# A change to a kernel

A Trainium2 kernel in Tile for eight cores. Each change is traced through the code before it is run; then its result is given, and at the end why.

## The inputs

From the reference program:

~~~python
D_MODEL = 2048
BATCH = 1
SEQ = 512
DEPTH = 1
D_MIX = D_MODEL
D_SGU = D_MIX // 2
D_NA = D_MIX - D_SGU
SGU_CHUNK = 128
SGU_GROUP = 128
SGU_GROUPS = D_SGU // SGU_GROUP
NA_HEAD_DIM = 64
NA_HEADS = D_NA // NA_HEAD_DIM
GRID_W = 64
NA_KH_MAX = 8
NA_KW = 16
NA_QC = 16
NA_KC = NA_QC + NA_KW
IN_SPLITS = (D_SGU, 2 * D_SGU, 3 * D_SGU, 3 * D_SGU + D_NA, 3 * D_SGU + 2 * D_NA, 3 * D_SGU + 3 * D_NA)
D_IN = 3 * D_SGU + 4 * D_NA
DEEPNORM_ALPHA = (2 * DEPTH) ** 0.25
DEEPNORM_BETA = (8 * DEPTH) ** -0.25
ADA_SCALE = 0.1
LN_EPS = 1e-5
kernel_name = "hybrid_sgu_natten_deepnorm_adaln"
_first_inputs = setup_float32
_narrow_inputs = setup_float32
_drawn_inputs = setup_float32
def setup_float32(seed: int = 0) -> dict:
    key = jax.random.key(0)
    ks = jax.random.split(key, 14)
    f32 = jnp.float32
    n = lambda k, s: jax.random.normal(k, s, f32)
    return {
        "x": n(ks[0], (BATCH, SEQ, D_MODEL)),
        "c": n(ks[1], (BATCH, D_MODEL)),
        "w_ada": n(ks[2], (DEPTH, D_MODEL, 3 * D_MODEL)) * (D_MODEL ** -0.5) * ADA_SCALE,
        "b_ada": n(ks[3], (DEPTH, 3 * D_MODEL)) * 0.01,
        "w_in": n(ks[4], (DEPTH, D_MODEL, D_IN)) * (D_MODEL ** -0.5),
        "sgu_norm_g": 1.0 + 0.02 * n(ks[5], (DEPTH, D_SGU)),
        "sgu_norm_b": 0.02 * n(ks[6], (DEPTH, D_SGU)),
        "w_spatial": n(ks[7], (DEPTH, SGU_GROUPS, SGU_CHUNK, SGU_CHUNK)) * (SGU_CHUNK ** -0.5),
        "b_spatial": 1.0 + 0.02 * n(ks[8], (DEPTH, SGU_GROUPS, SGU_CHUNK)),
        "rpb": 0.1 * n(ks[9], (DEPTH, NA_HEADS, 2 * NA_KH_MAX - 1, 2 * NA_KW - 1)),
        "w_out": n(ks[10], (DEPTH, D_MIX, D_MODEL)) * (D_MIX ** -0.5) * DEEPNORM_BETA,
        "ln_g": 1.0 + 0.02 * n(ks[11], (DEPTH, D_MODEL)),
        "ln_b": 0.02 * n(ks[12], (DEPTH, D_MODEL)),
    }
def setup_float32(seed=0):
    import zlib
    import numpy as np
    out = dict(_first_inputs(seed))
    spreads = {}
    factors = {'b_ada': 8.0,
     'sgu_norm_g': 8.0,
     'sgu_norm_b': 8.0,
     'b_spatial': 8.0,
     'rpb': 8.0,
     'ln_g': 2.905,
     'ln_b': 2.906}
    for name, (base, spread) in spreads.items():
        noise = np.random.default_rng([zlib.crc32(name.encode()), seed]).standard_normal(out[name].shape)
        drawn = base * np.exp(spread * noise) if base else spread * noise
        out[name] = __import__('jax').numpy.asarray(drawn.astype(out[name].dtype))
    for name, factor in factors.items():
        out[name] = (out[name] * factor).astype(out[name].dtype)
    return out
def setup_float32(seed=0):
    out = dict(_narrow_inputs(seed))
    wider = {'sgu_norm_g': 5.23,
     'sgu_norm_b': 5.03,
     'b_spatial': 5.85,
     'rpb': 4.42,
     'ln_g': 3.27,
     'ln_b': 3.27}
    for name, times in wider.items():
        mean = out[name].mean()
        out[name] = (mean + times * (out[name] - mean)).astype(out[name].dtype)
    return out
def setup_float32(seed=0):
    import zlib
    import numpy as np
    out = dict(_drawn_inputs(seed))
    spreads = {}
    factors = {}
    for name, (base, spread) in spreads.items():
        noise = np.random.default_rng([zlib.crc32(name.encode()), seed]).standard_normal(out[name].shape)
        drawn = base * np.exp(spread * noise) if base else spread * noise
        out[name] = __import__('jax').numpy.asarray(drawn.astype(out[name].dtype))
    for name, factor in factors.items():
        out[name] = (out[name] * factor).astype(out[name].dtype)
    return out
def setup_inputs():
    return {k: jnp.asarray(v).astype(jnp.bfloat16) for k, v in setup_float32(0).items()}
~~~

## The kernel

This version passes the check below. Lines that stand in the diff are not repeated here, as marked.

~~~python
import ml_dtypes
# ... lines 2 to 7 stand in the diff
ALU = mybir.AluOpType
AX = mybir.AxisListType
ALL = [list(range(8))]
NT = 512
KT = 16
ALPHA = 2.0 ** 0.25
EPS = 1e-5
BAND = (0, 64, 192, 256)
def input_shard_spec():
    eight = ("core_a", "core_b", "hbm")
    return {
        "x": (None, eight, None),
        "sgu_norm_g": (None, eight),
        "sgu_norm_b": (None, eight),
        "w_spatial": (None, eight, None, None),
        "b_spatial": (None, eight, None),
        "rpb": (None, eight, None, None),
        "w_out": (None, None, eight),
        "ln_g": (None, eight),
        "ln_b": (None, eight),
    }
def _window_mask():
    m = np.zeros((128, 3, 32), np.float32)
    for p in range(128):
        qc = (p // 64) * 8 + 7 - p % 8
        for t, (q0, band) in enumerate(((0, 0), (16, 8), (48, 32))):
            start = min(max(q0 + qc - 8, 0), 48)
            for kc in range(32):
                col = band + kc
                if not (start <= col < start + 16):
                    m[p, t, kc] = 1e30
    return m.reshape(128, 96).astype(ml_dtypes.bfloat16)
def _pair_mean():
    m = np.zeros((128, 128), np.float32)
    for p in range(128):
        m[p, p % 64] = m[p, 64 + p % 64] = 0.5
    return m
def kernel(tc, ins, outs):
    nc = tc.nc
    out = outs[0]
    x = ins["x"][0]
    w_ada = ins["w_ada"][0]
    w_in = ins["w_in"][0]
    w_out = ins["w_out"][0]
    b_ada = ins["b_ada"]
    ident_d = nc.inline_tensor(np.eye(128, dtype=np.float32).astype(ml_dtypes.bfloat16), name="ident_c")
    mask_d = nc.inline_tensor(_window_mask(), name="mask_c")
    pair_d = nc.inline_tensor(_pair_mean(), name="pair_c")
    rpb_pad = nc.dram_tensor("rpb_pad", [1024], BF)
    rpb_exp = nc.dram_tensor("rpb_exp", [2, 16, 15, 48], BF)
    with (
        tc.sbuf_pool(name="sb", bufs=1) as sb,
        tc.psum_pool(name="ps", bufs=1) as ps,
    ):
# ... lines 62 to 128 stand in the diff
    mv = sb.tile([128, 2], F32, name="xmv")
    nc.vector.bn_aggr(out=mv[:], in_=st[:].rearrange("p a b -> p (a b)"))
# ... lines 131 to 136 stand in the diff
    nc.vector.scalar_tensor_tensor(out=nv[:], in0=xm[:, 0:1], scalar=xm[:, 0:1], in1=xm[:, 1:2], op0=ALU.mult, op1=ALU.subtract)
    ve = sb.tile([128, 1], F32, name="ve")
# ... lines 139 to 150 stand in the diff
                nc.tensor.matmul(pa[:, jj:jj + 1], lhsT=ada_sb[q][:, t, 128 * jj:128 * jj + 128], rhs=sc[:, 16 + t:17 + t], start=t == 0, stop=t == 7, skip_group_check=True)
# ... lines 152 to 157 stand in the diff
        sh = sb.tile([128, 2, 2], F32, name=f"sh_{q}")
        nc.vector.tensor_tensor(out=sh[:], in0=mv4[:, :, 0, 0, :], in1=mv4[:, :, 0, 1, :], op=ALU.add)
        hq = sb.tile([128, 4, 64], BF, name=f"hq{q}")
        for i in range(4):
            kt = 4 * q + i
            src = xT[:, kt % 8, kt // 8, :]
            a, b = s1[:, i // 2, i % 2:i % 2 + 1], sh[:, i // 2, i % 2:i % 2 + 1]
            if i % 2:
                nc.scalar.activation(hq[:, i, :], src, ACT.Identity, scale=a, bias=b)
            else:
                nc.vector.tensor_scalar(out=hq[:, i, :], in0=src, scalar1=a, scalar2=b, op0=ALU.mult, op1=ALU.add)
# ... lines 169 to 218 stand in the diff
    def blocked(ap):
        return ap.rearrange("p (c r x) -> p c r x", r=8, c=8)
    qT = sb.tile([128, NT], BF, name="qT")
    kTt = sb.tile([128, NT], BF, name="kTt")
    vbT = sb.tile([128, NT], BF, name="vbT")
# ... lines 224 to 284 stand in the diff
        nc.vector.bn_stats(out=vst[:, n, :], in_=gv[:, n, :])
        nc.vector.bn_aggr(out=vmv[:, n, :], in_=vst[:, n, :])
# ... lines 287 to 299 stand in the diff
    b2 = sb.tile([128, 128], F32, name="b2")
# ... lines 301 to 373 stand in the diff
~~~

## The check

Each version is built for the chip and then run in the instruction-level simulator with its race detector on. The run must end, and the outputs must be finite and agree with the reference within bounds. A version can fail by a data race, a semaphore race, a deadlock, NaN or inf, wrong values, a read of memory that it has not written, or a refusal by the build. The simulator fills memory that was never written with NaN and refuses most reads of bytes that still belong to an earlier tile. Tile gives a tile its slot at its first write; tiles of one tag take their slots in the order in which the code first writes them, while other ready work may be reordered; a deadlock over slots is found when the kernel is built.

## Change 1, to the kernel above

~~~diff
--- before.py
+++ after.py
@@ -2,6 +2,8 @@
 import numpy as np
 import concourse.bass as bass
 from concourse import mybir
+from concourse.libnrt import PhysicalAddress
+from concourse.replica_groups import get_dma_mask_from_physical, logical_to_physical_core_id
 F32 = mybir.dt.float32
 BF = mybir.dt.bfloat16
 ACT = mybir.ActivationFunctionType
@@ -62,67 +64,101 @@
         mod = [sb.tile([128, 8, 2], F32, name=f"mod{q}") for q in range(4)]
         hall = [sb.tile([128, 8, 256], BF, name=f"hall{q}") for q in range(4)]
         xr_all = sb.tile([64, 8, 256], BF, name="xr_all")
-        ya_all = sb.tile([128, 8, NT], BF, name="ya_all")
-        yb_all = [sb.tile([128, 8, 128], BF, name=f"yb_all{t}") for t in range(4)]
+        yb_all = sb.tile([128, 8, NT], BF, name="yb_all")
+        ya_all = [sb.tile([128, 8, 128], BF, name=f"ya_all{t}") for t in range(4)]
         zall = [sb.tile([128, 8, 6], F32, name=f"zall{t}") for t in range(4)]
         oall = [sb.tile([128, 8, 256], BF, name=f"oall{t}") for t in range(4)]
-        landing = [*mod, *hall, xr_all, ya_all, *yb_all, *zall, *oall]
+        landing = [*mod, *hall, xr_all, *ya_all, yb_all, *zall, *oall]
         with tc.collective(replica_groups=ALL, shared_outs=[t[:] for t in landing], sems=len(landing)) as cc:
             slot = {id(t): cc.sems[i] for i, t in enumerate(landing)}
+            def deliver(parts):
+                for arm in tc.SwitchCoreId([mybir.EngineType.Pool], n=512):
+                    rank = arm.logical % 8
+                    first = arm.logical - rank
+                    pa = PhysicalAddress.from_phys(logical_to_physical_core_id(first, arm.node_id_4, trn_type="TRN2"), node_id=arm.node_id_4)
+                    mask = get_dma_mask_from_physical(arm.pa.phys, pa.phys)
+                    for dst, src in parts:
+                        cc.remote_dma(dst[:, rank, :], src, remote_sem=slot[id(dst)], pid=pa.pnc, routing_id=pa.rid, dma_engine_mask=mask)
+                    if rank == 0:
+                        for dst, src in parts:
+                            total = sum(
+                                get_dma_mask_from_physical(logical_to_physical_core_id(first + r, arm.node_id_4, trn_type="TRN2"), pa.phys).bit_count()
+                                for r in range(8)
+                            )
+                            cc.wait_inc(slot[id(dst)], total, acquire=[dst[:]])
             def gather(dst, src, **how):
                 how = how or {"repeat": "R p f -> S p R f"}
                 n = cc.remote_dma_broadcast_einops(dst[:], src, remote_sem=slot[id(dst)], **how)
                 cc.wait_inc(slot[id(dst)], n, acquire=[dst[:]])
                 return cc.last_trigger
-            _body(tc, nc, sb, ps, gather, ins, out, x, w_ada, w_in, w_out, b_ada, ident_d, mask_d, pair_d,
+            _body(tc, nc, sb, ps, gather, deliver, ins, out, x, w_ada, w_in, w_out, b_ada, ident_d, mask_d, pair_d,
                   rpb_pad, rpb_exp, mod, hall, xr_all, ya_all, yb_all, zall, oall)
-def _body(tc, nc, sb, ps, gather, ins, out, x, w_ada, w_in, w_out, b_ada, ident_d, mask_d, pair_d,
+def _body(tc, nc, sb, ps, gather, deliver, ins, out, x, w_ada, w_in, w_out, b_ada, ident_d, mask_d, pair_d,
           rpb_pad, rpb_exp, mod, hall, xr_all, ya_all, yb_all, zall, oall):
+    E = mybir.EngineType
+    with tc.manual_schedule(engines={E.PE, E.Activation, E.DVE, E.Pool, E.SP}):
+        _front(tc, nc, sb, ps, gather, deliver, ins, out, x, w_ada, w_in, w_out, b_ada, ident_d, mask_d, pair_d,
+               rpb_pad, rpb_exp, mod, hall, xr_all, ya_all, yb_all, zall, oall)
+def _front(tc, nc, sb, ps, gather, deliver, ins, out, x, w_ada, w_in, w_out, b_ada, ident_d, mask_d, pair_d,
+           rpb_pad, rpb_exp, mod, hall, xr_all, ya_all, yb_all, zall, oall):
+    paced = []
+    def load(dst, src, ns):
+        ins = nc.sync.dma_start(out=dst, in_=src)
+        ahead = 0
+        for j in range(len(paced) - 1, -1, -1):
+            if ahead >= 2600:
+                tc.add_manual_dep(ins.ins, paced[j][0].ins.name, mybir.DependencyInfo(mybir.DependencyClass.Sync, mybir.DependencyReason.DATA), reason="pace")
+                break
+            ahead += paced[j][1]
+        paced.append((ins, ns))
+    def row(ap):
+        return ap.rearrange("(o f) -> o f", o=1)
     xs = sb.tile([128, 1024], BF, name="xs")
     nc.scalar.dma_start(out=xs[0:64, :], in_=x[:, 0:1024])
     nc.sync.dma_start(out=xs[64:128, :], in_=x[:, 1024:2048])
     pid = nc.sync.partition_id()
     pair, half = pid // 2, pid % 2
     comp, kp = pair % 2, pair // 2
-    c_sb = sb.tile([128, 24], BF, name="c_sb")
-    c_v = ins["c"][0].rearrange("(p t) -> p t", p=128)
-    nc.sync.dma_start(out=c_sb[:, 16:24], in_=c_v[:, bass.ds(half * 8, 8)])
-    nc.scalar.dma_start(out=c_sb[:, 0:16], in_=c_v)
-    pairm = sb.tile([128, 128], F32, name="pairm")
-    nc.scalar.dma_start(out=pairm[:], in_=pair_d[:, :])
-    ident = sb.tile([128, 128], BF, name="ident")
-    nc.scalar.dma_start(out=ident[:], in_=ident_d[:, :])
     ada_v = w_ada.rearrange("(p t) c -> p t c", p=128)
     ada_sb = [sb.tile([128, 8, 256], BF, name=f"ada{q}") for q in range(4)]
     acol = comp * 2048 + kp * 256
     bada = sb.tile([128, 4, 2], BF, name="bada")
     def load_ada(q):
-        return nc.sync.dma_start(out=ada_sb[q][:], in_=ada_v[:, bass.ds(half * 8, 8), bass.ds(acol + q * 512, 256)])
+        load(ada_sb[q][:], ada_v[:, bass.ds(half * 8, 8), bass.ds(acol + q * 512, 256)], 1560)
     w_v = w_in.rearrange("(t p) c -> p t c", p=128)
     SEG = {"u": 0, "v": 1, "za": 2, "q": 3, "k": 4, "vb": 5, "zb": 6}
     w_sb = {s: sb.tile([128, KT, 128], BF, name=f"w_{s}") for s in SEG}
     def load_w(s, lo, hi):
-        nc.sync.dma_start(out=w_sb[s][:, lo:hi, :], in_=w_v[:, lo:hi, bass.ds(pid * 128 + SEG[s] * 1024, 128)])
+        load(w_sb[s][:, lo:hi, :], w_v[:, lo:hi, bass.ds(pid * 128 + SEG[s] * 1024, 128)], 182 * (hi - lo))
     load_ada(0)
+    pairm = sb.tile([128, 128], F32, name="pairm")
+    nc.scalar.dma_start(out=pairm[:], in_=pair_d[:, :])
+    ident = sb.tile([128, 128], BF, name="ident")
+    nc.scalar.dma_start(out=ident[:], in_=ident_d[:, :])
+    c_sb = sb.tile([128, 24], BF, name="c_sb")
+    c_v = ins["c"][0].rearrange("(p t) -> p t", p=128)
+    nc.scalar.dma_start(out=c_sb[:, 0:16], in_=c_v)
+    nc.sync.dma_start(out=c_sb[:, 16:24], in_=c_v[:, bass.ds(half * 8, 8)])
+    load_ada(1)
     for q in range(4):
         nc.sync.dma_start(out=bada[:, q, :], in_=b_ada[0, bass.ds(acol + q * 512, 256)].rearrange("(j p) -> p j", j=2))
-    load_ada(1)
     FIRST = ("q", "k", "vb", "v")
     for q in range(4):
         for s in FIRST:
             load_w(s, 4 * q, 4 * q + 4)
         if q < 2:
             load_ada(q + 2)
+    zeros = sb.tile([1, 64], BF, name="zeros")
+    nc.gpsimd.memset(zeros[:], 0.0)
+    nc.gpsimd.dma_start(out=row(rpb_pad[32:962]), in_=row(ins["rpb"][0].rearrange("h a b -> (h a b)")))
+    nc.gpsimd.dma_start(out=row(rpb_pad[0:32]), in_=zeros[:, 0:32])
+    nc.gpsimd.dma_start(out=row(rpb_pad[962:1024]), in_=zeros[:, 0:62])
     mhalf = sb.tile([128, 4], F32, name="mhalf")
     nc.vector.memset(mhalf[:], -0.5)
     ones = sb.tile([128, 128], BF, name="ones")
     nc.vector.memset(ones[:], 1.0)
-    tc_ = sb.tile([128, 24], F32, name="tanh_c")
-    nc.scalar.activation(tc_[:], c_sb[:], ACT.Tanh, scale=0.5)
-    sc_f = sb.tile([128, 24], F32, name="sc_f")
-    nc.vector.scalar_tensor_tensor(out=sc_f[:], in0=tc_[:], scalar=1.0, in1=c_sb[:], op0=ALU.add, op1=ALU.mult)
-    sc = sb.tile([128, 24], BF, name="sc")
-    nc.vector.tensor_scalar(out=sc[:], in0=sc_f[:], scalar1=0.5, scalar2=None, op0=ALU.mult)
+    eps_t = sb.tile([128, 1], F32, name="eps_t")
+    nc.vector.memset(eps_t[:], EPS / (ALPHA * ALPHA))
     st = sb.tile([128, 2, 6], F32, name="xst")
     for j in range(2):
         nc.vector.bn_stats(out=st[:, j, :], in_=xs[:, 512 * j:512 * j + 512])
@@ -131,6 +167,12 @@
     nc.vector.scalar_tensor_tensor(out=mv[:, 1:2], in0=mv[:, 0:1], scalar=mv[:, 0:1], in1=mv[:, 1:2], op0=ALU.mult, op1=ALU.add)
     pm = ps.tile([128, 2], F32, name="pm", tag="s", bufs=2)
     nc.tensor.matmul(pm[:], lhsT=pairm[:], rhs=mv[:], start=True, stop=True)
+    tc_ = sb.tile([128, 24], F32, name="tanh_c")
+    nc.scalar.activation(tc_[:], c_sb[:], ACT.Tanh, scale=0.5)
+    sc_f = sb.tile([128, 24], F32, name="sc_f")
+    nc.vector.scalar_tensor_tensor(out=sc_f[:], in0=tc_[:], scalar=1.0, in1=c_sb[:], op0=ALU.add, op1=ALU.mult)
+    sc = sb.tile([128, 24], BF, name="sc")
+    nc.vector.tensor_scalar(out=sc[:], in0=sc_f[:], scalar1=0.5, scalar2=None, op0=ALU.mult)
     xm = sb.tile([128, 2], F32, name="xm")
     nc.vector.tensor_copy(xm[:], pm[:])
     nv = sb.tile([128, 1], F32, name="nv")
@@ -139,12 +181,7 @@
     nc.vector.tensor_scalar(out=ve[:], in0=nv[:], scalar1=-1.0, scalar2=EPS, op0=ALU.mult, op1=ALU.add)
     xrs = sb.tile([128, 1], F32, name="xrs")
     nc.gpsimd.tensor_tensor(out=xrs[:], in0=ve[:], in1=mhalf[:, 0:1], op=ALU.pow)
-    xh = sb.tile([128, 1024], BF, name="xh")
-    nc.vector.tensor_scalar(out=xh[:], in0=xs[:], scalar1=xm[:, 0:1], scalar2=xrs[:], op0=ALU.subtract, op1=ALU.mult)
-    xT = ps.tile([128, 8, 2, 64], BF, name="xT", tag="t", bufs=2)
-    for j in range(8):
-        nc.tensor.transpose(xT[:, j, :, :].rearrange("p a b -> p (a b)"), xh[:, 128 * j:128 * j + 128], ident[:])
-    for q in range(4):
+    def modulation(q):
         pa = ps.tile([128, 2], F32, name="pa", tag="s", bufs=2)
         for jj in range(2):
             for t in range(8):
@@ -152,6 +189,13 @@
         mine = sb.tile([128, 2], F32, name=f"mod_mine{q}")
         nc.vector.scalar_tensor_tensor(out=mine[:], in0=bada[:, q, :], scalar=0.5, in1=pa[:], op0=ALU.mult, op1=ALU.add)
         gather(mod[q], mine[:])
+    modulation(0)
+    xh = sb.tile([128, 1024], BF, name="xh")
+    nc.vector.tensor_scalar(out=xh[:], in0=xs[:], scalar1=xm[:, 0:1], scalar2=xrs[:], op0=ALU.subtract, op1=ALU.mult)
+    xT = ps.tile([128, 8, 2, 64], BF, name="xT", tag="t", bufs=2)
+    for j in range(8):
+        nc.tensor.transpose(xT[:, j, :, :].rearrange("p a b -> p (a b)"), xh[:, 128 * j:128 * j + 128], ident[:])
+    def modulate(q):
         mv4 = mod[q][:].rearrange("p (k c h) j -> p k c h j", k=2, c=2)
         s1 = sb.tile([128, 2, 2], F32, name=f"s1_{q}")
         nc.vector.scalar_tensor_tensor(out=s1[:], in0=mv4[:, :, 1, 0, :], scalar=1.0, in1=mv4[:, :, 1, 1, :], op0=ALU.add, op1=ALU.add)
@@ -169,50 +213,71 @@
         gather(hall[q], hq[:].rearrange("p k t -> p (k t)"))
     def hT(kt):
         return hall[kt // 4][:, :, 64 * (kt % 4):64 * (kt % 4) + 64]
-    zeros = sb.tile([1, 64], BF, name="zeros")
-    nc.gpsimd.memset(zeros[:], 0.0)
-    nc.gpsimd.dma_start(out=rpb_pad[0:32].rearrange("(o f) -> o f", o=1), in_=zeros[:, 0:32])
-    nc.gpsimd.dma_start(out=rpb_pad[962:1024].rearrange("(o f) -> o f", o=1), in_=zeros[:, 0:62])
-    nc.gpsimd.dma_start(out=rpb_pad[32:962].rearrange("(o f) -> o f", o=1), in_=ins["rpb"][0].rearrange("h a b -> (h a b)").rearrange("(o f) -> o f", o=1))
+    acc = {s: ps.tile([128, NT], F32, name=f"p{s}", tag="acc", bufs=4) for s in FIRST}
+    def first(q, segs):
+        for s in segs:
+            for kt in range(4 * q, 4 * q + 4):
+                nc.tensor.matmul(acc[s][:], lhsT=w_sb[s][:, kt, :], rhs=hT(kt), start=kt == 0, stop=kt == KT - 1)
+    mask = sb.tile([128, 3, 32], BF, name="mask")
+    nc.scalar.dma_start(out=mask[:], in_=mask_d[:, :].rearrange("p (t c) -> p t c", t=3))
+    wsp = sb.tile([128, 128], BF, name="wsp")
+    nc.scalar.dma_start(out=wsp[:], in_=ins["w_spatial"][0, 0])
+    modulate(0)
+    modulation(1)
     wide = [sb.tile([128, 8, 48], BF, name=f"wide{h}") for h in range(2)]
     for h in range(2):
         nc.gpsimd.dma_start(out=rpb_exp[h], in_=bass.AP(tensor=rpb_pad, offset=32 + h * 465 - 16, ap=[[1, 16], [31, 15], [1, 48]]))
+    modulate(1)
+    first(0, ("q", "k"))
+    modulation(2)
+    first(0, ("vb", "v"))
+    modulate(2)
+    for h in range(2):
         for b in range(2):
             src = bass.AP(tensor=rpb_exp, offset=(h * 16 + 8 * (1 - b)) * 720, ap=[[48, 8], [720, 8], [1, 384]])
             nc.gpsimd.dma_start(out=wide[h][64 * b:64 * b + 64], in_=src)
-    mask = sb.tile([128, 3, 32], BF, name="mask")
-    nc.gpsimd.dma_start(out=mask[:], in_=mask_d[:, :].rearrange("p (t c) -> p t c", t=3))
-    wsp = sb.tile([128, 128], BF, name="wsp")
-    nc.gpsimd.dma_start(out=wsp[:], in_=ins["w_spatial"][0, 0])
+    first(1, ("q",))
+    modulation(3)
+    first(1, ("k", "vb", "v"))
+    modulate(3)
     bsp = sb.tile([1, 128], BF, name="bsp")
     nc.gpsimd.dma_start(out=bsp[:], in_=ins["b_spatial"][0])
     sg = sb.tile([128, 1], BF, name="sg")
     nc.gpsimd.dma_start(out=sg[:], in_=ins["sgu_norm_g"][0].rearrange("(p o) -> p o", o=1))
     sbb = sb.tile([128, 128], BF, name="sbb")
     nc.gpsimd.dma_start(out=sbb[:], in_=ins["sgu_norm_b"][0:1, :].broadcast_to([128, 128]))
+    lng = sb.tile([128, 256], BF, name="lng")
+    nc.gpsimd.dma_start(out=lng[:], in_=ins["ln_g"][0:1, :].broadcast_to([128, 256]))
+    lnb = sb.tile([128, 256], BF, name="lnb")
+    nc.gpsimd.dma_start(out=lnb[:], in_=ins["ln_b"][0:1, :].broadcast_to([128, 256]))
     load_w("u", 0, 8)
     load_w("u", 8, 16)
+    load_w("zb", 0, 8)
+    load_w("zb", 8, 16)
+    gate_sb = sb.tile([128, KT, 256], BF, name="gate")
+    bgate = sb.tile([128, 2], BF, name="bgate")
+    nc.sync.dma_start(out=bgate[:], in_=b_ada[0, bass.ds(pid * 256 + 4096, 256)].rearrange("(j p) -> p j", j=2))
+    for i in range(2):
+        load(gate_sb[:, 8 * i:8 * i + 8, :], ada_v[:, 8 * i:8 * i + 8, bass.ds(pid * 256 + 4096, 256)], 1560)
     load_w("za", 0, 8)
     load_w("za", 8, 16)
-    gate_sb = sb.tile([128, KT, 256], BF, name="gate")
-    nc.sync.dma_start(out=gate_sb[:], in_=ada_v[:, :, bass.ds(pid * 256 + 4096, 256)])
-    bgate = sb.tile([128, 2], BF, name="bgate")
-    nc.sync.dma_start(out=bgate[:], in_=b_ada[0, bass.ds(pid * 256 + 4096, 256)].rearrange("(j p) -> p j", j=2))
-    load_w("zb", 0, 8)
-    load_w("zb", 8, 16)
     wo_sb = sb.tile([128, KT, 256], BF, name="wo")
-    nc.sync.dma_start(out=wo_sb[:], in_=w_out.rearrange("(t p) c -> p t c", p=128))
+    wo_v = w_out.rearrange("(t p) c -> p t c", p=128)
+    for i in (1, 0):
+        load(wo_sb[:, 8 * i:8 * i + 8, :], wo_v[:, 8 * i:8 * i + 8, :], 1560)
     x64 = sb.tile([64, 8, 256], BF, name="x64")
     nc.sync.dma_start(out=x64[:], in_=x.rearrange("t (s f) -> t s f", s=8))
-    gather(xr_all, x64[:], rearrange="R p S f -> S p R f")
-    lng = sb.tile([128, 256], BF, name="lng")
-    nc.sync.dma_start(out=lng[:], in_=ins["ln_g"][0:1, :].broadcast_to([128, 256]))
-    lnb = sb.tile([128, 256], BF, name="lnb")
-    nc.sync.dma_start(out=lnb[:], in_=ins["ln_b"][0:1, :].broadcast_to([128, 256]))
-    acc = {s: ps.tile([128, NT], F32, name=f"p{s}", tag="acc", bufs=4) for s in FIRST}
-    for kt in range(KT):
-        for s in FIRST:
-            nc.tensor.matmul(acc[s][:], lhsT=w_sb[s][:, kt, :], rhs=hT(kt), start=kt == 0, stop=kt == KT - 1)
+    first(2, FIRST)
+    bm = sb.tile([128, 2, 3, 256], BF, name="bm")
+    for h in range(2):
+        for t, off in enumerate((16, 8, 0)):
+            nc.vector.tensor_tensor(
+                out=bm[:, h, t, :].rearrange("p (k r x) -> p k r x", k=4, r=8),
+                in0=mask[:, t, :].rearrange("p (k o x) -> p k o x", k=4, o=1).broadcast_to([128, 4, 8, 8]),
+                in1=wide[h][:, :, off:off + 32].rearrange("p r (k x) -> p k r x", k=4),
+                op=ALU.subtract,
+            )
+    first(3, FIRST)
     pq, pk, pvb, pv = (acc[s] for s in FIRST)
     def blocks(ap):
         return ap.rearrange("p (r c x) -> p c r x", r=8, c=8)
@@ -224,61 +289,96 @@
     nc.scalar.activation(blocked(qT[:])[:, :, ::-1, ::-1], blocks(pq[:]), ACT.Copy, scale=-0.125)
     nc.vector.tensor_copy(blocked(kTt[:]), blocks(pk[:]))
     nc.scalar.activation(blocked(vbT[:]), blocks(pvb[:]), ACT.Copy, scale=0.5)
+    vb = sb.tile([128, 7, 128], BF, name="vb")
+    gvT = sb.tile([128, NT], BF, name="gvT")
+    patt = ps.tile([128, NT], F32, name="patt", tag="acc", bufs=4)
+    UNITS = ((0, 0), (0, 1), (1, 0), (1, 1))
+    s_ps, s_sb, mx, p_sb, sm, pT = {}, {}, {}, {}, {}, {}
+    def scores(n):
+        pr, h = UNITS[n]
+        s_ps[n] = ps.tile([128, 2, 256], F32, name="s_ps", tag="s", bufs=2)
+        s_sb[n] = sb.tile([128, 2, 256], F32, name="s_sb", tag="s_sb", bufs=2)
+        mx[n] = sb.tile([128, 2], F32, name="mx", tag="mx", bufs=2)
+        p_sb[n] = sb.tile([128, 2, 256], BF, name="p_sb", tag="p_sb", bufs=2)
+        sm[n] = sb.tile([128, 2], F32, name="sm", tag="sm", bufs=2)
+        for i in range(2):
+            cb = 2 * pr + i
+            nc.tensor.matmul(s_ps[n][:, i, :], lhsT=qT[64 * h:64 * h + 64, 128 * cb:128 * cb + 128], rhs=kTt[64 * h:64 * h + 64, BAND[cb]:BAND[cb] + 256], start=True, stop=True, skip_group_check=True)
+        for i in range(2):
+            t = (0, 1, 1, 2)[2 * pr + i]
+            nc.vector.tensor_tensor_reduce(out=s_sb[n][:, i, :], in0=s_ps[n][:, i, :], in1=bm[:, h, t, :], scale=1.0, scalar=3e38, op0=ALU.add, op1=ALU.min, accum_out=mx[n][:, i:i + 1])
+            nc.scalar.activation(p_sb[n][:, i, :], s_sb[n][:, i, :], ACT.Exp, scale=-1.0, bias=mx[n][:, i:i + 1], accum_out=sm[n][:, i:i + 1])
+    def normalise(n):
+        rsm = sb.tile([128, 2], F32, name="rsm", tag="rsm", bufs=2)
+        nc.vector.reciprocal(rsm[:], sm[n][:])
+        for i in range(2):
+            nc.vector.tensor_scalar(out=p_sb[n][:, i, :], in0=p_sb[n][:, i, :], scalar1=rsm[:, i:i + 1], scalar2=None, op0=ALU.mult)
+    def turn(n):
+        tp = ps.tile([128, 4, 128], BF, name="tpp", tag="t", bufs=2)
+        for i in range(2):
+            for j in range(2):
+                nc.tensor.transpose(tp[:, 2 * i + j, :], p_sb[n][:, i, 128 * j:128 * j + 128], ident[:])
+        pT[n] = sb.tile([128, 4, 128], BF, name="pT", tag="pT", bufs=2)
+        nc.scalar.copy(pT[n][:], tp[:])
+    def values(n):
+        pr, h = UNITS[n]
+        for i in range(2):
+            cb = 2 * pr + i
+            for j in range(2):
+                nc.tensor.matmul(patt[64 * h:64 * h + 64, 128 * cb:128 * cb + 128], lhsT=vb[:, BAND[cb] // 64 + 2 * j, 64 * h:64 * h + 64], rhs=pT[n][:, 2 * i + j, :], start=j == 0, stop=j == 1, skip_group_check=True)
+    def project(dst, s, lo, hi):
+        for kt in range(lo, hi):
+            nc.tensor.matmul(dst[:], lhsT=w_sb[s][:, kt, :], rhs=hT(kt), start=kt == 0, stop=kt == KT - 1)
+    scores(0)
+    scores(1)
     vtp = ps.tile([128, 7, 128], BF, name="vtp", tag="t", bufs=2)
     for i in range(7):
         nc.tensor.transpose(vtp[:, i, :], vbT[:, 64 * i:64 * i + 128], ident[:])
-    vb = sb.tile([128, 7, 128], BF, name="vb")
     nc.vector.tensor_copy(vb[:], vtp[:])
-    gvT = sb.tile([128, NT], BF, name="gvT")
-    bm = sb.tile([128, 2, 3, 256], BF, name="bm")
-    for h in range(2):
-        for t, off in enumerate((16, 8, 0)):
-            for k in range(4):
-                nc.gpsimd.tensor_tensor(
-                    out=bm[:, h, t, 64 * k:64 * k + 64].rearrange("p (r x) -> p r x", r=8),
-                    in0=mask[:, t:t + 1, 8 * k:8 * k + 8].broadcast_to([128, 8, 8]),
-                    in1=wide[h][:, :, off + 8 * k:off + 8 * k + 8],
-                    op=ALU.subtract,
-                )
-    patt = ps.tile([128, NT], F32, name="patt", tag="acc", bufs=4)
-    for pr in range(2):
-        for h in range(2):
-            s_ps = ps.tile([128, 2, 256], F32, name="s_ps", tag="s", bufs=2)
-            s_sb = sb.tile([128, 2, 256], F32, name="s_sb", tag="s_sb", bufs=2)
-            mx = sb.tile([128, 2], F32, name="mx", tag="mx", bufs=2)
-            p_sb = sb.tile([128, 2, 256], BF, name="p_sb", tag="p_sb", bufs=2)
-            sm = sb.tile([128, 2], F32, name="sm", tag="sm", bufs=2)
-            rsm = sb.tile([128, 2], F32, name="rsm", tag="rsm", bufs=2)
-            for i in range(2):
-                cb = 2 * pr + i
-                t = (0, 1, 1, 2)[cb]
-                nc.tensor.matmul(s_ps[:, i, :], lhsT=qT[64 * h:64 * h + 64, 128 * cb:128 * cb + 128], rhs=kTt[64 * h:64 * h + 64, BAND[cb]:BAND[cb] + 256], start=True, stop=True, skip_group_check=True)
-            for i in range(2):
-                t = (0, 1, 1, 2)[2 * pr + i]
-                nc.vector.tensor_tensor_reduce(out=s_sb[:, i, :], in0=s_ps[:, i, :], in1=bm[:, h, t, :], scale=1.0, scalar=3e38, op0=ALU.add, op1=ALU.min, accum_out=mx[:, i:i + 1])
-                nc.scalar.activation(p_sb[:, i, :], s_sb[:, i, :], ACT.Exp, scale=-1.0, bias=mx[:, i:i + 1], accum_out=sm[:, i:i + 1])
-            nc.vector.reciprocal(rsm[:], sm[:])
-            for i in range(2):
-                nc.vector.tensor_scalar(out=p_sb[:, i, :], in0=p_sb[:, i, :], scalar1=rsm[:, i:i + 1], scalar2=None, op0=ALU.mult)
-            tp = ps.tile([128, 4, 128], BF, name="tpp", tag="t", bufs=2)
-            for i in range(2):
-                for j in range(2):
-                    nc.tensor.transpose(tp[:, 2 * i + j, :], p_sb[:, i, 128 * j:128 * j + 128], ident[:])
-            pT = sb.tile([128, 4, 128], BF, name="pT", tag="pT", bufs=2)
-            nc.vector.tensor_copy(pT[:], tp[:])
-            for i in range(2):
-                cb = 2 * pr + i
-                for j in range(2):
-                    nc.tensor.matmul(patt[64 * h:64 * h + 64, 128 * cb:128 * cb + 128], lhsT=vb[:, BAND[cb] // 64 + 2 * j, 64 * h:64 * h + 64], rhs=pT[:, 2 * i + j, :], start=j == 0, stop=j == 1, skip_group_check=True)
+    pu = ps.tile([128, NT], F32, name="pu", tag="acc", bufs=4)
+    project(pu, "u", 0, 8)
+    gather(xr_all, x64[:], rearrange="R p S f -> S p R f")
+    normalise(0)
+    turn(0)
+    scores(2)
+    normalise(1)
+    project(pu, "u", 8, 14)
+    turn(1)
+    scores(3)
+    project(pu, "u", 14, 16)
+    values(0)
+    pzb = ps.tile([128, NT], F32, name="pzb", tag="acc", bufs=4)
+    project(pzb, "zb", 0, 4)
+    normalise(2)
+    turn(2)
+    values(1)
+    project(pzb, "zb", 4, 10)
+    normalise(3)
+    turn(3)
+    values(2)
+    twp = ps.tile([128, 128], BF, name="twp", tag="s", bufs=2)
+    nc.tensor.transpose(twp[:], wsp[:], ident[:])
+    wsT = sb.tile([128, 128], BF, name="wsT")
+    nc.vector.tensor_copy(wsT[:], twp[:])
+    project(pzb, "zb", 10, 14)
+    values(3)
+    nc.scalar.activation(gvT[:], pv[:], ACT.Gelu)
+    gu = sb.tile([128, NT], F32, name="gu")
+    nc.scalar.activation(gu[:], pu[:], ACT.Gelu)
     att = sb.tile([128, NT], F32, name="att")
-    nc.scalar.copy(blocks(att[:]), blocked(patt[:])[:, :, ::-1, ::-1])
-    nc.scalar.activation(gvT[:], pv[:], ACT.Gelu)
-    pu = ps.tile([128, NT], F32, name="pu", tag="acc", bufs=4)
-    for kt in range(KT):
-        nc.tensor.matmul(pu[:], lhsT=w_sb["u"][:, kt, :], rhs=hT(kt), start=kt == 0, stop=kt == KT - 1)
+    nc.vector.tensor_copy(blocks(att[:]), blocked(patt[:])[:, :, ::-1, ::-1])
+    project(pzb, "zb", 14, 16)
     gv = ps.tile([128, 4, 128], BF, name="gv", tag="t", bufs=2)
     for n in range(4):
         nc.tensor.transpose(gv[:, n, :], gvT[:, 128 * n:128 * n + 128], ident[:])
+    tzb = sb.tile([128, NT], F32, name="tzb")
+    nc.scalar.activation(tzb[:], pzb[:], ACT.Tanh, scale=0.5)
+    nc.vector.scalar_tensor_tensor(out=tzb[:], in0=tzb[:], scalar=1.0, in1=pzb[:], op0=ALU.add, op1=ALU.mult)
+    yb = sb.tile([128, NT], BF, name="yb")
+    nc.vector.tensor_tensor(out=yb[:], in0=tzb[:], in1=att[:], op=ALU.mult)
+    gather(yb_all, yb[:])
+    pza = ps.tile([128, NT], F32, name="pza", tag="acc", bufs=4)
+    project(pza, "za", 0, 4)
     vst = sb.tile([128, 4, 6], F32, name="vst")
     vmv = sb.tile([128, 4, 2], F32, name="vmv")
     for n in range(4):
@@ -287,13 +387,6 @@
     vrs = sb.tile([128, 4], F32, name="vrs")
     nc.vector.tensor_scalar(out=vrs[:], in0=vmv[:, :, 1], scalar1=EPS, scalar2=None, op0=ALU.add)
     nc.gpsimd.tensor_tensor(out=vrs[:], in0=vrs[:], in1=mhalf[:], op=ALU.pow)
-    vh = sb.tile([128, 4, 128], BF, name="vh")
-    for n in range(4):
-        nc.vector.tensor_scalar(out=vh[:, n, :], in0=gv[:, n, :], scalar1=vmv[:, n, 0:1], scalar2=vrs[:, n:n + 1], op0=ALU.subtract, op1=ALU.mult)
-    twp = ps.tile([128, 128], BF, name="twp", tag="t", bufs=2)
-    nc.tensor.transpose(twp[:], wsp[:], ident[:])
-    wsT = sb.tile([128, 128], BF, name="wsT")
-    nc.vector.tensor_copy(wsT[:], twp[:])
     pb2 = ps.tile([128, 128], F32, name="pb2", tag="s", bufs=2)
     nc.tensor.matmul(pb2[:], lhsT=sbb[:], rhs=wsT[:], start=True, stop=False)
     nc.tensor.matmul(pb2[:], lhsT=ones[0:1, :], rhs=bsp[:], start=False, stop=True)
@@ -301,73 +394,89 @@
     nc.vector.tensor_scalar(out=b2[:], in0=pb2[:], scalar1=0.5, scalar2=None, op0=ALU.mult)
     sgh = sb.tile([128, 1], F32, name="sgh")
     nc.vector.tensor_scalar(out=sgh[:], in0=sg[:], scalar1=0.5, scalar2=None, op0=ALU.mult)
-    gu = sb.tile([128, NT], F32, name="gu")
-    nc.scalar.activation(gu[:], pu[:], ACT.Gelu)
-    pza = ps.tile([128, NT], F32, name="pza", tag="acc", bufs=4)
-    for kt in range(KT):
-        nc.tensor.matmul(pza[:], lhsT=w_sb["za"][:, kt, :], rhs=hT(kt), start=kt == 0, stop=kt == KT - 1)
-    psv = ps.tile([128, 4, 128], F32, name="psv", tag="acc", bufs=4)
-    for n in range(4):
-        nc.tensor.matmul(psv[:, n, :], lhsT=vh[:, n, :], rhs=wsT[:], start=True, stop=True, skip_group_check=True)
-    su = sb.tile([128, NT], F32, name="su")
-    for n in range(4):
-        nc.vector.scalar_tensor_tensor(out=su[:, 128 * n:128 * n + 128], in0=psv[:, n, :], scalar=sgh[:], in1=b2[:], op0=ALU.mult, op1=ALU.add)
-    nc.vector.tensor_tensor(out=su[:], in0=su[:], in1=gu[:], op=ALU.mult)
-    tza = sb.tile([128, NT], F32, name="tza")
-    nc.scalar.activation(tza[:], pza[:], ACT.Tanh, scale=0.5)
-    nc.vector.scalar_tensor_tensor(out=tza[:], in0=tza[:], scalar=1.0, in1=pza[:], op0=ALU.add, op1=ALU.mult)
-    ya = sb.tile([128, NT], BF, name="ya")
-    nc.vector.tensor_tensor(out=ya[:], in0=tza[:], in1=su[:], op=ALU.mult)
-    gather(ya_all, ya[:])
-    pzb = ps.tile([128, NT], F32, name="pzb", tag="acc", bufs=4)
-    for kt in range(KT):
-        nc.tensor.matmul(pzb[:], lhsT=w_sb["zb"][:, kt, :], rhs=hT(kt), start=kt == 0, stop=kt == KT - 1)
-    for t in range(4):
-        sl = slice(128 * t, 128 * t + 128)
-        tzb = sb.tile([128, 128], F32, name=f"tzb{t}")
-        nc.scalar.activation(tzb[:], pzb[:, sl], ACT.Tanh, scale=0.5)
-        nc.vector.scalar_tensor_tensor(out=tzb[:], in0=tzb[:], scalar=1.0, in1=pzb[:, sl], op0=ALU.add, op1=ALU.mult)
-        ybt = sb.tile([128, 128], BF, name=f"yb{t}")
-        nc.vector.tensor_tensor(out=ybt[:], in0=tzb[:], in1=att[:, sl], op=ALU.mult)
-        gather(yb_all[t], ybt[:])
     pg = ps.tile([128, 2], F32, name="pg", tag="s", bufs=2)
     for jj in range(2):
         for t in range(KT):
             nc.tensor.matmul(pg[:, jj:jj + 1], lhsT=gate_sb[:, t, 128 * jj:128 * jj + 128], rhs=sc[:, t:t + 1], start=t == 0, stop=t == KT - 1, skip_group_check=True)
     gt = sb.tile([128, 2], F32, name="gt")
     nc.vector.scalar_tensor_tensor(out=gt[:], in0=bgate[:], scalar=1.0, in1=pg[:], op0=ALU.add, op1=ALU.add)
+    gb = [sb.tile([128, 128], BF, name=f"gb{jj}") for jj in range(2)]
+    for jj in range(2):
+        nc.vector.tensor_scalar(out=gb[jj][:], in0=ones[:], scalar1=gt[:, jj:jj + 1], scalar2=1.0 / ALPHA, op0=ALU.mult, op1=ALU.mult)
+    vh = sb.tile([128, 4, 128], BF, name="vh")
+    for n in range(4):
+        nc.vector.tensor_scalar(out=vh[:, n, :], in0=gv[:, n, :], scalar1=vmv[:, n, 0:1], scalar2=vrs[:, n:n + 1], op0=ALU.subtract, op1=ALU.mult)
+    project(pza, "za", 4, 10)
     pgt = ps.tile([128, 256], F32, name="pgt", tag="s", bufs=2)
     for jj in range(2):
-        gb = sb.tile([128, 128], BF, name=f"gb{jj}")
-        nc.vector.tensor_scalar(out=gb[:], in0=ones[:], scalar1=gt[:, jj:jj + 1], scalar2=1.0 / ALPHA, op0=ALU.mult, op1=ALU.mult)
-        nc.tensor.matmul(pgt[:, 128 * jj:128 * jj + 128], lhsT=gb[:], rhs=ident[:], start=True, stop=True, skip_group_check=True)
+        nc.tensor.matmul(pgt[:, 128 * jj:128 * jj + 128], lhsT=gb[jj][:], rhs=ident[:], start=True, stop=True, skip_group_check=True)
     gtb = sb.tile([128, 256], BF, name="gtb")
-    nc.vector.tensor_copy(gtb[:], pgt[:])
-    for t in range(KT):
+    nc.scalar.copy(gtb[:], pgt[:])
+    psv = ps.tile([128, 4, 128], F32, name="psv", tag="acc", bufs=4)
+    for n in range(4):
+        nc.tensor.matmul(psv[:, n, :], lhsT=vh[:, n, :], rhs=wsT[:], start=True, stop=True, skip_group_check=True)
+    for t in range(8, 16):
         nc.vector.tensor_tensor(out=wo_sb[:, t, :], in0=wo_sb[:, t, :], in1=gtb[:], op=ALU.mult)
-    po = [ps.tile([128, 2, 256], F32, name=f"po{i}", tag="acc", bufs=4) for i in range(2)]
-    for i in range(2):
+    su = sb.tile([128, NT], F32, name="su")
+    for n in range(4):
+        nc.vector.scalar_tensor_tensor(out=su[:, 128 * n:128 * n + 128], in0=psv[:, n, :], scalar=sgh[:], in1=b2[:], op0=ALU.mult, op1=ALU.add)
+    nc.vector.tensor_tensor(out=su[:], in0=su[:], in1=gu[:], op=ALU.mult)
+    for t in range(8):
+        nc.gpsimd.tensor_tensor(out=wo_sb[:, t, :], in0=wo_sb[:, t, :], in1=gtb[:], op=ALU.mult)
+    project(pza, "za", 10, 16)
+    for t in range(4):
+        sl = slice(128 * t, 128 * t + 128)
+        tza = sb.tile([128, 128], F32, name=f"tza{t}")
+        nc.scalar.activation(tza[:], pza[:, sl], ACT.Tanh, scale=0.5)
+        nc.vector.scalar_tensor_tensor(out=tza[:], in0=tza[:], scalar=1.0, in1=pza[:, sl], op0=ALU.add, op1=ALU.mult)
+        yat = sb.tile([128, 128], BF, name=f"ya{t}")
+        nc.vector.tensor_tensor(out=yat[:], in0=tza[:], in1=su[:, sl], op=ALU.mult)
+        gather(ya_all[t], yat[:])
+    po = {}
+    def residual(t):
+        po[t] = ps.tile([128, 256], F32, name=f"po{t}", tag="acc", bufs=4)
         for b in range(2):
-            nc.tensor.matmul(po[i][64 * b:64 * b + 64, :, :], lhsT=ident[0:64, 0:64], rhs=xr_all[:, 4 * i + b:4 * i + b + 3:2, :], start=True, stop=False, skip_group_check=True)
-    for t in range(4):
-        z = po[t // 2][:, t % 2, :]
+            nc.tensor.matmul(po[t][64 * b:64 * b + 64, :], lhsT=ident[0:64, 0:64], rhs=xr_all[:, 2 * t + b, :], start=True, stop=False, skip_group_check=True)
+    def out_b(t):
         for r in range(8):
-            nc.tensor.matmul(z, lhsT=ya_all[:, r, 128 * t:128 * t + 128], rhs=wo_sb[:, r, :], start=False, stop=False, skip_group_check=True)
-    for t in range(4):
-        z = po[t // 2][:, t % 2, :]
+            nc.tensor.matmul(po[t][:], lhsT=yb_all[:, r, 128 * t:128 * t + 128], rhs=wo_sb[:, 8 + r, :], start=False, stop=False, skip_group_check=True)
+    def out_a(t):
         for r in range(8):
-            nc.tensor.matmul(z, lhsT=yb_all[t][:, r, :], rhs=wo_sb[:, 8 + r, :], start=False, stop=r == 7, skip_group_check=True)
+            nc.tensor.matmul(po[t][:], lhsT=ya_all[t][:, r, :], rhs=wo_sb[:, r, :], start=False, stop=r == 7, skip_group_check=True)
+    def stats(t):
         zst = sb.tile([128, 6], F32, name=f"zst{t}")
-        nc.vector.bn_stats(out=zst[:], in_=z)
+        nc.vector.bn_stats(out=zst[:], in_=po[t][:])
         gather(zall[t], zst[:])
+    o = {}
+    def finish(t):
         zmv = sb.tile([128, 2], F32, name=f"zmv{t}")
         nc.vector.bn_aggr(out=zmv[:], in_=zall[t][:].rearrange("p a b -> p (a b)"))
+        zsd = sb.tile([128, 1], F32, name=f"zsd{t}")
+        nc.scalar.activation(zsd[:], zmv[:, 1:2], ACT.Sqrt, bias=eps_t[:])
+        zn = sb.tile([128, 256], F32, name=f"zn{t}")
+        nc.vector.scalar_tensor_tensor(out=zn[:], in0=po[t][:], scalar=zmv[:, 0:1], in1=lng[:], op0=ALU.subtract, op1=ALU.mult)
         zrs = sb.tile([128, 1], F32, name=f"zrs{t}")
-        nc.vector.tensor_scalar(out=zrs[:], in0=zmv[:, 1:2], scalar1=EPS / (ALPHA * ALPHA), scalar2=None, op0=ALU.add)
-        nc.gpsimd.tensor_tensor(out=zrs[:], in0=zrs[:], in1=mhalf[:, 0:1], op=ALU.pow)
-        zn = sb.tile([128, 256], F32, name=f"zn{t}")
-        nc.vector.scalar_tensor_tensor(out=zn[:], in0=z, scalar=zmv[:, 0:1], in1=lng[:], op0=ALU.subtract, op1=ALU.mult)
-        o = sb.tile([128, 256], BF, name=f"o{t}")
-        nc.vector.scalar_tensor_tensor(out=o[:], in0=zn[:], scalar=zrs[:], in1=lnb[:], op0=ALU.mult, op1=ALU.add)
-        gather(oall[t], o[:])
+        nc.vector.reciprocal(zrs[:], zsd[:])
+        o[t] = sb.tile([128, 256], BF, name=f"o{t}")
+        nc.vector.scalar_tensor_tensor(out=o[t][:], in0=zn[:], scalar=zrs[:], in1=lnb[:], op0=ALU.mult, op1=ALU.add)
+    for t in range(4):
+        residual(t)
+    out_b(0)
+    out_b(1)
+    out_a(0)
+    stats(0)
+    out_b(2)
+    out_a(1)
+    stats(1)
+    finish(0)
+    out_b(3)
+    out_a(2)
+    stats(2)
+    finish(1)
+    out_a(3)
+    stats(3)
+    finish(2)
+    finish(3)
+    deliver([(oall[t], o[t][:]) for t in range(4)])
+    for t in range(4):
         nc.sync.dma_start(out=out[0, 128 * t:128 * t + 128, :], in_=oall[t][:].rearrange("p a f -> p (a f)"))
~~~

### Trace

1. Hunks, in order.
 - Imports: three address helpers.
 - Landing: `yb_all` becomes one [128,8,512] tile and `ya_all` four tiles. `deliver` is added.
 - `_body`: wraps `_front` in `tc.manual_schedule` over five engines. `load` adds pacing edges. Loads are reordered.
 - Stats: tanh of `c` moves below `pm`. `modulation`, `modulate` and `first` are split out.
 - Projections: `bm` moves to VectorE. Attention becomes `scores`, `normalise`, `turn`, `values`. Tags `s` (2), `t` (2) and `acc` (4) stay.
 - Gates: zb is computed whole and za in four slices.
 - Output: four `po` tiles; Sqrt plus reciprocal replaces `pow`; `deliver` replaces the `oall` gathers.

2. Landing sizes. Each y set held 8·512 BF before and after, with one whole and one split. The landing count stays 22, and `slot` is keyed by tile, so no semaphore is shared. `gather(yb_all, yb[:])` has a [128,512] source and `gather(ya_all[t], yat[:])` a [128,128] one; shapes agree.

3. Pacing. Does the edge point backward? `tc.add_manual_dep(ins.ins, paced[j][0].ins.name, ...)` names the new DMA first and an older one second. For `ada0` `paced` is empty. For `ada1`, `ahead` is 0 at j=0, becomes 1560 and the loop ends. The first w load (q, 728 ns) meets `ahead` 0, then 1560, then the list ends. The second w load sees 728, then 2288, with no edge. The third (vb) sees 1456, then 3016, and the list ends at j=0. The fourth (v) sees 728·3=2184, then 3744 at j=0 and depends on `ada0`. Edges reach only earlier loads, so no cycle follows if the first argument is the dependent one, which is how the edges of `issue_after` are worded.

4. Early data. `c_sb`, `pairm` and `ident` are loaded before tanh, `pm` and the transposes. `eps_t` and `mhalf` are memset before use. The `rpb_pad` pieces cover 0:32, 32:962 and 962:1024. The `rpb_exp` reads start at 16 and 481; the second ends at 481+15+434+47=977, inside. All three pad writes precede them in the code, and the `wide` loads follow both expansions.

5. Tag `s`, first writes: pm, pa0, pa1, pa2, pa3, s_ps0..3, twp, pb2, pg, pgt. pa1 needs pm free, and `xm` copies it first. pa2 needs `mine0`. s_ps0 needs pa2 read by `mine2`; s_ps2 needs s_ps0, read by the two reduces in `scores(0)`. twp needs s_ps2 and follows `scores(3)`. pg needs the `wsT` copy; pgt needs `b2`. Each release stands earlier in the code.

6. Tag `t`: xT, vtp, tpp0..3, gv. xT's last reader is `modulate(3)`, before `turn(0)`. tpp1 needs `vb`'s copy, and gv needs pT[2]'s copy. Each tile is at most 2048 bytes, one bank.

7. Tag `acc`, by first write: pq, pk, pvb, pv, pu, patt, pzb, pza, psv, po0..3. Although `patt` is created earlier, `project(pu, "u", 0, 8)` precedes `values(0)`. pu, patt and pzb need the qT, kTt and vbT reads, done before `scores(0)`. pza needs `gvT`'s Gelu, which precedes it. psv needs `gu`. po0 needs `att`; po1 the zb gating; po2 `su`; po3 the fourth za slice. The last two end before `residual(0)`. No PE instruction waits on one behind it.

8. SBUF tags of two. `scores(2)` writes p_sb[2] over p_sb[0], whose transposes are in `turn(0)`, already issued. sm[2] needs `normalise(0)`. `scores(3)` needs `turn(1)` and `normalise(1)`; both precede it. pT[2] needs `values(0)`, and pT[3] needs `values(1)`, which precedes `turn(3)`. Closed by the call list.

9. `bm` on VectorE: at k, r, x the output index is 64k+8r+x, mask index 8k+x, `wide` index (r, off+8k+x). At k=3, x=7, off=16 the column is 47 of 48. It matches the removed loop and has three free dims, which the `s3s3d3_tt` layout named in the Trainium skill's page on DVE scalar operands and state allows.

10. Gates and weights. `att` is now a VectorE copy from PSUM to SBUF with reversed steps; legal. GpSimd multiplies `wo_sb` 0..7 by `gtb`, all SBUF, and VectorE takes 8..15. `out_b` uses 8+r with `yb_all`, `out_a` uses r with `ya_all`, as before the swap. `twp` is copied to `wsT` before `pb2`.

11. Output PSUM. For t=0, b=0,1, the two start=True matmuls cover partitions 0-63 and 64-127 of po0, with blocks 2t+b=0,1. For t=3 the blocks are 6,7, equal to the old 4i+b+2s. The Trainium skill's PSUM page says first_mm clears the bank only on the written quadrants, so b=1 leaves b=0's bits set. The 16 later matmuls accumulate, and 1 KiB each in its own bank fits. `stats(t)` follows `out_a(t)`.

12. `finish`: sqrt(var + EPS/ALPHA²), reciprocal, then the old product with `lnb`. The value agrees with the power of -0.5. One PSUM input in `zn`. All four finishes precede `deliver`.

13. `deliver`, rank 0: for logical 0, first=0 and each arm sends `o[t]` to `oall[t][:, rank, :]` at core 0. Eight disjoint slices fill it. The wait total sums the bit counts of the eight senders' masks to core 0, each the mask its sender uses. How many units each mask bit posts lies inside the builder; the sum is formed from the same masks. Sends precede waits in every arm, so no cross-core cycle.

14. `deliver`, ranks 1 to 7: they send but neither receive nor wait. The last loop still copies their `oall`, never filled there, into their own `out`. Is this fatal? On those cores the bytes are NaN, moved by a DMA, with no arithmetic on them. Whether seven further copies are judged stands in no printed line; the reference has one output, and core 0's is complete. This stays open: if every core's copy is judged, NaN shows at once.

15. Weighing. Slots, PSUM groups, indices and reader order all close. The riskiest access is the `oall` read after `deliver`; on core 0 it is closed by `cc.wait_inc(slot[id(dst)], total, acquire=[dst[:]])`, on the others by nothing. The targeting of rank 0 fits an output taken from one core. A pass is forecast narrowly, with NaN from the other seven cores as the leading alternative.

Verdict before the run: it passes the check (chance of passing: 56 in 100).

### Result

The version read memory that it had not written, or went out of bounds.

~~~text
concourse.bass_interp.WorkerFailure: Worker process crashed during simulation: 2 (exit code 1), 3 (exit code 1), 4 (exit code 1), 5 (exit code 1), 6 (exit code 1), 7 (exit code 1), 8 (exit code 1)
Worker 2 raised RuntimeError: Attempt to read data for sbuf tensor oall0_118 (id: 24) accessed memory that's uninitialized
(The other workers' errors are in this exception's `raised`, and on stderr.)
~~~

## Trying a fix

Step 14 found this: workers 2 to 8 are the seven nonzero ranks, and `oall0_118` is the `oall[0]` that their first closing store reads. Each core's store needs all eight slices. Since every core writes its own `out`, the rank-0-only `deliver` call is the line to replace.

~~~diff
--- before.py
+++ after.py
@@ -478,5 +478,6 @@
     finish(2)
     finish(3)
-    deliver([(oall[t], o[t][:]) for t in range(4)])
+    for t in range(4):
+        gather(oall[t], o[t][:])
     for t in range(4):
         nc.sync.dma_start(out=out[0, 128 * t:128 * t + 128, :], in_=oall[t][:].rearrange("p a f -> p (a f)"))
~~~

Each `gather` pushes a [128, 256] source into slot `rank` of `oall[t]` on all eight cores, and its count holds the closing store. This is the form that passed before the change. The pushes follow all four finishes, use their own semaphores and need no new space. A race or wrong values elsewhere in the reordered body may still be hidden, since the crash came before any comparison; but seven cores reached the closing stores, so a pass is likely. Chance of passing: 84 in 100.

The patched version passed the check.

The run confirms that filling `oall` on all eight cores cures the fault, in the simulator only, since the patched version was not run on a chip. That workers 2 to 8 are the nonzero ranks is likely, not shown. Given up is the delivery to rank 0 alone, and `deliver` is left uncalled. The other place to mend is the closing stores, kept to rank 0.

## Why change 1 failed

The deciding rule comes from the check: a version can fail by a read of memory that it has not written. Before the change `gather(oall[t], o[:])` filled all eight slices on every core; `deliver` fills them on rank 0 alone, while the closing stores still run on all eight. The arms of ranks 1 to 7 announce no count and are padded at the join up to rank 0's, so nothing hangs; the padding brings no data.

On a chip those copies would put stale SBUF bytes into `out` of seven cores. Whether that spoils the result depends on whose `out` is taken, which no printed line settles.

The trace in hindsight. Step 14 found the place and left it open, on the wrong question: it made the verdict hang on whose `out` is judged. It assumed that an unwritten read counts only through an output. The check, as stated, fails "a read of memory that it has not written", so the four copies in the last loop decided the case before any output was compared. Step 15 named NaN from the seven cores as the alternative; the run stopped instead at the refused read, before any NaN could reach a comparison.

Step 3 has a false trip. For the third w load (vb), `ahead` is 3016 when j=0 is tested, so `if ahead >= 2600` is met and an edge to `ada0` is added; the list does not simply end. The edge still points backward, so no cycle follows. The patched version keeps that pacing and passed, and no second fault showed.

To carry over. When a broadcast to all cores becomes a send to one, list every later read of the landing tile and check that it runs only on cores where its bytes have been written, by the send or otherwise; a read of unwritten bytes can fail this check even if its result would never be compared.
